# Two-layer conditioned encoder with attention branches, gated recurrence and expert retrieval

A Trainium2 kernel in Tile, and a series of changes to it. Each change is traced through the code, then its result is given.

The kernel runs two encoder layers over 256 tokens of width 1024 as a list of jobs, most of which multiply one 128-column weight block into a PSUM bank. Most weights are loaded into a three-slot `raw` ring and split on ScalarE and VectorE into `whi` and `wlo` tiles of eight chunks, and `prod` sums three TensorE products per chunk. While these jobs run, generators held in `Background` lanes trace attention pairs, differential heads, the recurrence and the top-k search between them. Tiles share slots by tag (`t1k`, `pts`, `e0`, `e1`, one tag per PSUM bank), and Tile orders each slot's next first write behind the readers of the earlier tile. `behind` adds further ordering for the splits, and `drain` ends all generators before a phase reuses their buffers.

## The inputs

The reference program's inputs, by name, type and shape:

~~~text
x: float32 [1, 256, 1024]
c: float32 [1, 1024]
w_ada: float32 [2, 1024, 6144]
b_ada: float32 [2, 6144]
w_in: float32 [2, 1024, 8960]
b_gate: float32 [2, 4096]
a_sink: float32 [2, 8]
b_rpb: float32 [2, 8, 15, 31]
c_lambda: float32 [2, 4, 64]
c_norm_g: float32 [2, 512]
d_conv_w: float32 [2, 4, 512]
d_conv_b: float32 [2, 512]
d_wa: float32 [2, 2, 8, 64, 64]
d_ba: float32 [2, 2, 512]
d_wx: float32 [2, 2, 8, 64, 64]
d_bx: float32 [2, 2, 512]
d_lam: float32 [2, 2, 512]
w_branch: float32 [2, 4, 512, 1024]
w_out: float32 [2, 1024, 1024]
ln_g: float32 [2, 2, 1024]
ln_b: float32 [2, 2, 1024]
p_wq: float32 [2, 1024, 2048]
p_subkeys: float32 [2, 8, 2, 128, 128]
p_u: float32 [2, 16384, 1024]
p_v: float32 [2, 16384, 1024]
~~~

## The kernel

This version passes the check below. Parts that the changes do not touch are left out, as marked.

~~~python
import math
from collections import deque
from contextlib import ExitStack
from itertools import cycle
import numpy as np
import concourse.bass as bass
import concourse.tile as tile
from concourse import mybir
F32 = mybir.dt.float32
F32R = mybir.dt.float32r
BF = mybir.dt.bfloat16
F16 = mybir.dt.float16
I32 = mybir.dt.int32
U32 = mybir.dt.uint32
AF = mybir.ActivationFunctionType
OP = mybir.AluOpType
AX = mybir.AxisListType.X
DEPTH, T, D = 2, 256, 1024
NC8 = 8
ALPHA = (2.0 * DEPTH) ** 0.25
EPS = 1e-5
NEG = -1e30
NAREA = 3
NCAND = 4 * 16 + 12 * 4
LATE = 320 + DEPTH * 384
VLAST = 3
GSCALE = 4096.0
P_BADA, P_BG, P_LNG, P_LNB = 0, 96, 160, 192
P_NG, P_CW, P_CB, P_BA, P_BX, P_LAM = 224, 232, 264, 272, 288, 304
NPRM = 320
C_ID, C_IOTA, C_COS, C_SIN, C_MASK = 0, 128, 256, 512, 768
NCST = 1216
AQ, AK, AV, BQ, BK, BV, CQ, CK, CV, DX, DG, GATE = 0, 4, 5, 6, 10, 14, 18, 22, 26, 30, 34, 38
ADA = [n for m in range(8) for n in (8 + m, m)] + list(range(16, 48))
class Background:
    def __init__(self, width):
        self.active, self.pending = [None] * width, deque()
    def add(self, make):
        self.pending.append(make)
# ... lines 40 to 49 left out
    def round(self):
        return any([self.step(i) is not None for i in range(len(self.active))])
# ... lines 52 to 59 left out
    def __init__(self, tc, engine):
        self.tc, self.engine = tc, engine
    def __getattr__(self, name):
        f = getattr(self.engine, name)
        return lambda *a, **k: self.tc.keep_in_program_order(f(*a, **k))
class Job:
    def __init__(self, src=None, mm=None, post=None, func=None, pre=None):
        self.src, self.mm, self.post, self.func, self.pre = src, mm, post, func, pre
        self.ready, self.hooks, self.area, self.split = False, [], False, None
def hybrid_encoder(tc, A, stop=None, dump=None):
    nc = tc.nc
    es = ExitStack()
    with es:
        pass
        pp = es.enter_context(tc.tile_pool(name="persist", bufs=1))
        big = es.enter_context(tc.tile_pool(name="big", bufs=1))
        hp = es.enter_context(tc.tile_pool(name="hp", bufs=1))
        st = es.enter_context(tc.tile_pool(name="stream", bufs=2))
        wk = es.enter_context(tc.tile_pool(name="work", bufs=2))
        dr = es.enter_context(tc.tile_pool(name="dram", bufs=1, space=bass.MemoryType.DRAM))
        ps = es.enter_context(tc.tile_pool(name="psum", bufs=1, space=bass.MemoryType.PSUM))
        _body(tc, nc, A, pp, big, hp, st, wk, ps, dr, stop, dump)
def _body(tc, nc, A, pp, big, hp, st, wk, ps, dr, stop, dump):
    V, S, PE = nc.vector, nc.scalar, nc.tensor
    VB, SB = InOrder(tc, V), InOrder(tc, S)
    def bank(k, shape, dt=F32, name="bk"):
        return ps.tile(shape, dt, name=f"{name}{k}", tag=f"k{k}")
    prm = pp.tile([128, NPRM], F32, name="prm")
    nc.sync.dma_start(prm, A["prm"])
    xd = dr.tile([128, NC8, T], F32, name="xd")
    mods = [pp.tile([128, 48], F32, name=f"mods{l}") for l in range(DEPTH)]
    sink = pp.tile([128, 16], F32, name="sink")
    lam = pp.tile([128, DEPTH], F32, name="lamv")
    cst = pp.tile([128, C_MASK], F32, name="cst")
    ident, iota = (cst[:, o:o + 128] for o in (C_ID, C_IOTA))
    cos, sin = cst[:, C_COS:C_COS + T], cst[:, C_SIN:C_SIN + T]
    mska = pp.tile([128, 2, 128], BF, name="mska")
    mskb = pp.tile([128, 64], BF, name="mskb")
    idbf = pp.tile([128, 128], BF, name="idbf")
    iota16 = pp.tile([128, 128], F16, name="iota16")
    ones = pp.tile([128, 1], F32, name="ones")
    sp2 = pp.tile([128, 16], F32, name="sp2")
    spn = pp.tile([128, 16], F32, name="spn")
    hba = pp.tile([128, 32], F32, name="hba")
    hbg = pp.tile([128, 64], F32, name="hbg")
    fold = pp.tile([128, 2, 2, NC8], F32, name="fold")
    opsc = pp.tile([128, NC8], F32, name="opsc")
    state = {"left": [], "leaving": []}
    def make_cact(parts=(0, 1)):
        if 0 in parts:
            one = wk.tile([1, 128], F32, name="onerow", tag="t1k", bufs=5)
            V.memset(one, 1.0)
            state["crow"] = one, []
            for k in range(2):
                c = wk.tile([1, 512], F32, name="crow", tag=f"e{k}", bufs=1)
                th = wk.tile([1, 512], F32, name="silu", tag="pts", bufs=2)
                S.dma_start(c, A["c"][:, k * 512:(k + 1) * 512])
                S.activation(th, c, AF.Tanh, scale=0.5)
                V.scalar_tensor_tensor(c, th, 1.0, c, op0=OP.add, op1=OP.mult)
                state["crow"][1].append(c)
        if 1 in parts:
            one, cs = state["crow"]
            cact = wk.tile([128, D], F32, name="cact", tag="cx", bufs=1)
            for k in range(2):
                p = bank(4 + k, [128, 512], name="cb")
                PE.matmul(p, one, cs[k], start=True, stop=True)
                S.activation(cact[:, k * 512:(k + 1) * 512], p, AF.Copy, scale=0.5)
            state["cact"] = cact
    make_cact()
    def late_setup():
        nc.sync.dma_start(cst, A["cst"][:, :C_MASK])
        late = state["raws"][:, NAREA * D:]
        tmp = late[:, :320]
        nc.sync.dma_start(tmp, A["cst"][:, C_MASK:])
        for t, n in ((sink, "a_sink"),):
            nc.sync.dma_start(t, bass.AP(tensor=A[n].tensor, offset=A[n].offset, ap=[[0, 128], [1, 16]]))
        V.tensor_copy(mska, tmp[:, :256].rearrange("p (a b) -> p a b", a=2))
        V.tensor_copy(mskb, tmp[:, 256:])
        V.tensor_copy(idbf, ident)
        V.tensor_copy(iota16, iota)
        V.memset(ones, 1.0)
        V.tensor_scalar(hba, prm[:, P_BA:P_BA + 32], 0.5, None, op0=OP.mult)
        V.tensor_scalar(hbg, prm[:, P_BG:P_BG + 64], 0.5, None, op0=OP.mult)
        lt = late[:, 320:320 + DEPTH * 256].rearrange("p (l a b d) -> p l a b d", l=DEPTH, a=2, b=2)
        nc.sync.dma_start(lt.rearrange("p l a b d -> p (l a b d)"),
                          bass.AP(tensor=A["c_lambda"].tensor, offset=A["c_lambda"].offset, ap=[[0, 128], [1, DEPTH * 256]]))
        d2 = late[:, 320 + DEPTH * 256:].rearrange("p (a d) -> p a d", d=64)
        V.tensor_tensor(d2, lt.rearrange("p l a b d -> p (l a) b d")[:, :, 0], lt.rearrange("p l a b d -> p (l a) b d")[:, :, 1], op=OP.mult)
        s4 = wk.tile([128, DEPTH, 2], F32, name="lams", tag="tiny")
        V.tensor_reduce(s4.rearrange("p l a -> p (l a)"), d2, AX, OP.add)
        e4 = wk.tile([128, DEPTH, 2], F32, name="lame", tag="tiny")
        S.activation(e4, s4, AF.Exp)
        for l in range(DEPTH):
            V.tensor_tensor(lam[:, l:l + 1], e4[:, l, 0:1], e4[:, l, 1:2], op=OP.subtract)
            V.tensor_scalar(lam[:, l:l + 1], lam[:, l:l + 1], 0.8 - 0.6 * math.exp(-0.3 * l), None, op0=OP.add)
        lm = prm[:, P_LAM:P_LAM + 16]
        w = wk.tile([128, 6, 16], F32, name="sp", tag="tiny")
        V.tensor_scalar(w[:, 0], lm, -1.0, None, op0=OP.mult)
        V.tensor_tensor(w[:, 1], w[:, 0], lm, op=OP.min)
        S.activation(w[:, 1], w[:, 1], AF.Exp)
        V.tensor_scalar(w[:, 2], w[:, 1], 2.0, None, op0=OP.add)
        V.reciprocal(w[:, 3], w[:, 2])
        V.tensor_tensor(w[:, 2], w[:, 1], w[:, 3], op=OP.mult)
        V.tensor_tensor(w[:, 3], w[:, 2], w[:, 2], op=OP.mult)
        V.tensor_scalar(w[:, 4], w[:, 3], 2.0 / 19, 2.0 / 17, op0=OP.mult, op1=OP.add)
        for k in (15, 13, 11, 9, 7, 5, 3, 1):
            V.tensor_tensor(w[:, 4], w[:, 4], w[:, 3], op=OP.mult)
            V.tensor_scalar(w[:, 4], w[:, 4], 2.0 / k, None, op0=OP.add)
        V.tensor_tensor(w[:, 4], w[:, 4], w[:, 2], op=OP.mult)
        V.scalar_tensor_tensor(w[:, 5], w[:, 0], 0.0, w[:, 4], op0=OP.max, op1=OP.add)
        V.tensor_scalar(sp2, w[:, 5], 2.0, None, op0=OP.mult)
        V.tensor_scalar(spn, w[:, 5], -4.0, None, op0=OP.mult)
    bgs = dict(attn=Background(2), tail=Background(1), lru=Background(1), small=Background(1), topk=Background(1))
    def drain():
        drain_small()
        drain_small()
        while any([b.round() for b in bgs.values()]):
            pass
    def drained(b):
        while b.round():
            pass
    def drain_small():
        for make in state["left"]:
            bgs["small"].add(make)
        state["left"], state["leaving"] = state["leaving"], []
        drained(bgs["small"])
    def split_hi(hi, src, scale=1.0):
        return S.activation(hi, src, AF.Copy, scale=scale)
    def split_lo(lo, src, hi):
        return V.tensor_tensor(lo, src, hi.bitcast(F32), op=OP.subtract)
    def prod(out, whi, wlo, xhi, xlo, n, start=True, stop=True):
        for c in range(n):
            PE.matmul(out, wlo(c), xhi(c), start=start and c == 0, stop=False)
            PE.matmul(out, whi(c), xlo(c), start=False, stop=False)
            PE.matmul(out, whi(c), xhi(c), start=False, stop=stop and c == n - 1)
# ... lines 195 to 206 left out
    def mains(ks):
        state["banks"] = cycle(ks)
    def main_bank(shape, name):
        return bank(next(state["banks"]), shape, name=name)
    def new_chunks(name):
        return big.tile([128, 8, T], F32, name=name, tag="gB2")
    def new_areas(tag, more=0):
        state["areas"] = big.tile([128, NAREA, 2, NC8, 128], F32R, name="areas", tag="gB0")
        state["raws"] = big.tile([128, NAREA * D + more], F32, name="raws", tag=tag)
    def area_load(i, j):
        nc.sync.dma_start(state["raws"][:, i * D:(i + 1) * D], j.src)
    def area_split(i, j):
        raw = state["raws"][:, i * D:(i + 1) * D].rearrange("p (c m) -> p c m", c=NC8)
        j.split = state["areas"][:, i, 0], state["areas"][:, i, 1]
        split_hi(j.split[0], raw)
        split_lo(j.split[1], raw, j.split[0])
    def behind(*ins):
        es = ExitStack()
        for i in ins:
            es.enter_context(tc.issue_after(i.ins))
        return es
    def new_h():
        hi = hp.tile([128, NC8, T], F32R, name="hhi", tag="hhi")
        lo = hp.tile([128, NC8, T], F32R, name="hlo", tag="hlo")
        return hi, lo
    def stats(r, m, direct):
        if m == 0:
            state["ss"] = wk.tile([128, 2, T], F32, name="lnss", tag="pts", bufs=2)
            state["rs"] = [r]
            S.activation(state["ss"][:, 1], r, AF.Square)
            return
        ss = state["ss"]
        sq = wk.tile([128, T], F32, name="sq", tag="t1k", bufs=5)
        S.activation(sq, r, AF.Square)
        if m < NC8 - direct:
            V.tensor_tensor(ss[:, 0], state["rs"][0], r, op=OP.add)
            state["rs"] = [ss[:, 0]]
        else:
            state["rs"].append(r)
        state["stats_end"] = V.tensor_tensor(ss[:, 1], ss[:, 1], sq, op=OP.add)
    def rsqrt(y, hv):
        w = wk.tile([128, 2, 2], F32, name="newton", tag="newton")
        V.tensor_scalar(w[:, 0].bitcast(I32), hv.bitcast(I32), -0.5, float(0x5f3759df - 2 ** 31 - 2 ** 22), op0=OP.mult, op1=OP.add)
        for k in range(3):
            for t in range(2):
                V.scalar_tensor_tensor(w[:, 1, t:t + 1], w[:, 0, t:t + 1], w[:, 0, t:t + 1], hv[:, t:t + 1], op0=OP.mult, op1=OP.mult)
            V.scalar_tensor_tensor(w[:, 0] if k < 2 else y, w[:, 1], 1.5, w[:, 0], op0=OP.subtract, op1=OP.mult)
    def bcast_col(out, col):
        PE.transpose(out, col.to_broadcast([128, 128]), ident)
    def norm(r, emit):
        with behind(state["stats_end"]):
            lows = split_his(nsplit + 1 + sum(j.area for j in srcs[nsplit:nsplit + NAREA]))
            half = NC8 // 2
            split_los([[a[:, :half] for a in x] for x in lows])
        stp = bank(7, [128, 2, 2], name="lnst")
        for i, xs in enumerate((state["rs"], [state["ss"][:, 1]])):
            for k, x in enumerate(xs):
                for t in range(2):
                    PE.matmul(stp[:, i, t:t + 1], x[:, t * 128:(t + 1) * 128], ones, start=i == k == t == 0, stop=k == len(xs) - 1,
                              skip_group_check=True)
        w = wk.tile([128, 4, 2], F32, name="lnw", tag="lnw")
        V.tensor_scalar(w[:, 0], stp[:, 0], -1.0 / D, None, op0=OP.mult)
        V.tensor_scalar(w[:, 1], stp[:, 1], 1.0 / D, EPS, op0=OP.mult, op1=OP.add)
        for t in range(2):
            V.scalar_tensor_tensor(w[:, 2, t:t + 1], w[:, 0, t:t + 1], w[:, 0, t:t + 1], w[:, 1, t:t + 1], op0=OP.mult, op1=OP.subtract)
        V.tensor_scalar(w[:, 3], w[:, 2], -0.5, EPS / 2, op0=OP.mult, op1=OP.max)
        rs = wk.tile([128, 2, 2], F32, name="rs", tag="rs")
        rsqrt(rs[:, 0], w[:, 3])
        with behind(V.tensor_tensor(rs[:, 1], w[:, 0], rs[:, 0], op=OP.mult)):
            split_los([[a[:, half:] for a in x] for x in lows])
        b = [bank(6 + i, [128, T], name="lnb") for i in range(2)]
        for i in range(2):
            for t in range(2):
                bcast_col(b[i][:, t * 128:(t + 1) * 128], rs[:, i, t:t + 1])
        for ms in ((0,), (1, 2), (3, 4), (5, 6), (7,)):
            for i, op in enumerate((OP.mult, OP.add)):
                for m in ms:
                    V.tensor_tensor(r[:, m], r[:, m], b[i], op=op)
            for m in ms:
                emit(m)
    def norm_to_h(r, hi, lo, sc, sh, g, b):
# ... lines 288 to 294 left out
        def emit(m):
            h = wk.tile([128, T], F32, name="hf", tag="t1k", bufs=5)
            S.activation(h, r[:, m], AF.Identity, scale=fold[:, 0, 0, m:m + 1], bias=fold[:, 0, 1, m:m + 1])
            marks["hi"] = split_hi(hi[:, m], h)
            marks["lo"] = split_lo(lo[:, m], h, hi[:, m])
        norm(r, emit)
        for m in range(NC8):
            S.activation(r[:, m], r[:, m], AF.Identity, scale=fold[:, 1, 0, m:m + 1], bias=fold[:, 1, 1, m:m + 1])
        S.dma_start(xd, r)
        state["behind"] = (marks["hi"], marks["lo"])
    jobs = []
    begin_areas = []
    def areas_of(js, before, n):
        for i, j in enumerate(js[:NAREA]):
            j.area = True
            before[n].hooks.append(lambda i=i, j=j: area_load(i, j))
            before[n + 1 + i].hooks.append(lambda i=i, j=j: area_split(i, j))
    def start_chunk(m):
# ... lines 313 to 318 left out
        h = wk.tile([128, T], F32, name="hf", tag="t1k", bufs=5)
# ... lines 320 to 322 left out
    def start_x():
        x = new_chunks("x0")
        new_areas("gB1", LATE)
        nc.sync.dma_start(x, A["x"])
        state["x"] = x
        state["ada"] = big.tile([128, 8, 2, D], F32, name="ada0", tag="gA")
        for m in range(NC8):
            ada_load(0, m, state["ada"][:, m])
            if m % 2 == 1 and m // 2 < NAREA:
                j = begin_areas[0][m // 2]
                area_load(m // 2, j)
                area_split(m // 2, j)
        load(NAREA + NRAW)
    def start_end():
        x = state["x"]
        S.activation(x, x, AF.Copy, scale=ALPHA)
        S.dma_start(xd, x)
    def layer(l):
        pv = lambda o, w=1: prm[:, o:o + w]
        def mix_begin():
            m = big.tile([128, 64, T], F32, name="mixA", tag="gA")
            state["m"] = m
            state["bh"] = (big.tile([128, 24, T], F32R, name="mixB0", tag="gB0"), big.tile([128, 8, T], F32R, name="mixB2", tag="gB2"))
            mains((0, 1, 5))
            mf = m.rearrange("p a b -> p (a b)")
            state["wblk"] = mf[:, 55 * 256:63 * 256].rearrange("p (k j) -> p k j", k=16)
            nc.sync.dma_start(state["wblk"], A["d_w"][l])
            state["dxp"] = mf[:, 34 * 256:34 * 256 + 4 * 260].rearrange("p (c t) -> p c t", c=4)
            V.memset(state["dxp"][:, :, 0:2], 0.0)
            V.memset(state["dxp"][:, :, 258:259], 0.0)
        def w_in_job(n, post):
            def mm(hi, lo):
                out = main_bank([128, T], name="main")
                state["out"] = out
                xh, xl = state["h"]
                prod(out, lambda c: hi[:, c], lambda c: lo[:, c], lambda c: xh[:, c], lambda c: xl[:, c], NC8)
                return out
            return Job(src=A["w_in"][l, n], mm=mm, post=post)
        def rope_post(n, slot, scale):
            def post(out):
                dst = state["m"][:, slot]
                rot = wk.tile([128, T], F32, name="ropet", tag="t1k", bufs=5)
                S.activation(dst, out, AF.Copy, scale=scale)
                for a, b in ((0, 32), (32, 0), (64, 96), (96, 64)):
                    nc.sync.dma_start(rot[a:a + 32], dst[b:b + 32])
                def gen(lane):
                    yield 0.0
                    V.tensor_tensor(dst, dst, cos, op=OP.mult)
                    V.tensor_tensor(rot, rot, sin, op=OP.mult)
                    V.tensor_tensor(dst, dst, rot, op=OP.add)
                state["leaving"].append(gen)
            return post
        def copy_post(slot, scale=1.0):
            def post(out):
                S.activation(state["m"][:, slot], out, AF.Copy, scale=scale)
            return post
        def v_post(dst):
            def post(out):
                raw = wk.tile([128, T], F32, name="vx", tag="t1k", bufs=5)
                S.activation(raw, out, AF.Copy)
                def gen(lane):
                    yield 0.0
                    p = bank(2, [128, 2, 128], name="vt")
                    for t in range(2):
                        PE.transpose(p[:, t], raw[:, t * 128:(t + 1) * 128], ident)
                    V.tensor_copy(dst(), p)
                state["leaving"].append(gen)
            return post
        def vdst(slot, n, k):
            def f():
                v = state["m"][:, slot:slot + n].rearrange("p a b -> p (a b)").rearrange("p (t e) -> p t e", t=2)
                return v[:, :, k * 128:(k + 1) * 128]
            return f
        def vtok(slot, n):
            return state["m"][:, slot:slot + n].rearrange("p a b -> p (a b)").rearrange("p (t e) -> p t e", t=2)
        def bchunk(a, k):
            k = 16 * a + k
            return state["bh"][0][:, k] if k < 24 else state["bh"][1][:, k - 24]
        def bsplit(src, k):
            split_hi(bchunk(0, k), src)
            split_lo(bchunk(1, k), src, bchunk(0, k))
        def to_keys(e, lane):
            pt = bank(3 + lane, [128, 2, T], name="pt")
            for t in range(2):
                for kc in range(2):
                    PE.transpose(pt[:, kc, t * 128:(t + 1) * 128], e[:, t, kc * 128:(kc + 1) * 128], ident)
            S.activation(e, pt, AF.Copy)
            return e
        def e_tile(lane, g):
            if lane == 0:
                return wk.tile([128, 2, T], F32, name="e", tag=f"e{g}", bufs=1)
            return wk.tile([128, 2, T], F32, name="e", tag="pts", bufs=2)
        def scores(s, q, k, pb, mask):
            for t in range(2):
                PE.matmul(s[:, t], q[pb:pb + 64, t * 128:(t + 1) * 128], k[pb:pb + 64], start=True, stop=mask is None)
                if mask is not None:
                    mask(s, t)
        def mask_a(s, t):
            PE.matmul(s[:, t, 128 * (1 - t):128 * (2 - t)], idbf, mska[:, t], start=False, stop=True)
        def mask_b(s, t):
            PE.matmul(s[:, t].rearrange("p (a b) -> p a b", a=4), idbf, mskb[:, None, :].to_broadcast([128, 4, 64]), start=False, stop=True)
        def pair(lane, branch, c):
            m = state["m"]
            o = bank(6 + lane, [128, T], name="o")
            vsl, pts = [], []
            for g in range(2):
                pb = 64 * g
                h = c + 4 * g if branch == 0 else 2 * c + g
                if branch == 0:
                    vsl.append(lambda kc, g=g: vtok(21, 1)[:, kc, 64 * g:64 * g + 64])
                else:
                    vsl.append(lambda kc, h=h: vtok(22, 4)[:, kc, 64 * h:64 * h + 64])
                s = bank(3 + lane, [128, 2, T], name="s")
                if branch == 0:
                    scores(s, m[:, c], m[:, 4], pb, mask_a)
                else:
                    scores(s, m[:, 5 + c], m[:, 9 + c], pb, mask_b)
                w = wk.tile([128, 5, 2], F32, name="aw", tag=f"aw{lane}", bufs=2)
                e = e_tile(lane, g)
                if branch == 0:
                    V.tensor_reduce(w[:, 0], s, AX, OP.max)
                    V.tensor_scalar(w[:, 1], w[:, 0], sink[:, 8 * l + h:8 * l + h + 1], -1.0, op0=OP.max, op1=OP.mult)
                    for t in range(2):
                        S.activation(e[:, t], s[:, t], AF.Exp, bias=w[:, 1, t:t + 1], accum_out=w[:, 2, t:t + 1])
                    S.activation(w[:, 3], w[:, 1], AF.Exp, bias=sink[:, 8 * l + h:8 * l + h + 1])
                else:
                    for t in range(2):
                        V.tensor_tensor_reduce(out=e[:, t], in0=s[:, t], in1=state["bias"][:, t, h], scale=1.0, scalar=-3e38,
                                               op0=OP.add, op1=OP.max, accum_out=w[:, 0, t:t + 1])
                    V.tensor_scalar(w[:, 1], w[:, 0], -1.0, None, op0=OP.mult)
                    for t in range(2):
                        S.activation(e[:, t], e[:, t], AF.Exp, bias=w[:, 1, t:t + 1], accum_out=w[:, 2, t:t + 1])
                yield 1.0
                if branch == 0:
                    V.tensor_tensor(w[:, 2], w[:, 2], w[:, 3], op=OP.add)
                V.reciprocal(w[:, 4], w[:, 2])
                for t in range(2):
                    V.tensor_scalar(e[:, t], e[:, t], w[:, 4, t:t + 1], None, op0=OP.mult)
                yield 0.6
                yield 0.0
                if branch:
                    yield 0.0
                pts.append(to_keys(e, lane))
                yield 0.9
            for kc in range(2):
                for g in range(2):
                    PE.matmul(o[64 * g:64 * g + 64], vsl[g](kc), pts[g][:, kc], start=kc == 0, stop=kc == 1)
            bsplit(o, 4 * branch + c)
        def load_bias():
            b = state["m"][:, 39:55].rearrange("p a b -> p (a b)").rearrange("p (t h k) -> p t h k", h=8, t=2)
            state["bias"] = b
            for t in range(2):
                nc.sync.dma_start(b[:, t].rearrange("p h k -> p (h k)"), A["rpb"][l, t])
        def head_c(lane, c):
            m = state["m"]
            e = []
            w = wk.tile([128, 2, 5, 2], F32, name="cw", tag="cw", bufs=2)
            s = [bank(3 + g, [128, 2, T], name="s") for g in range(2)]
            q, k = m[:, 13 + c], m[:, 17 + c]
            for t in range(2):
                for g in range(2):
                    p = slice(64 * g, 64 * g + 64)
                    PE.matmul(s[g][:, t], q[p, t * 128:(t + 1) * 128], k[p], start=True, stop=True)
            for g in range(2):
                V.tensor_reduce(w[:, g, 0], s[g], AX, OP.max)
                V.tensor_scalar(w[:, g, 1], w[:, g, 0], -1.0, None, op0=OP.mult)
                e.append(e_tile(c % 2, g))
                for t in range(2):
                    S.activation(e[g][:, t], s[g][:, t], AF.Exp, bias=w[:, g, 1, t:t + 1], accum_out=w[:, g, 2, t:t + 1])
            yield 1.8
            V.reciprocal(w[:, :, 4], w[:, :, 2])
            V.tensor_scalar(w[:, 1, 4], w[:, 1, 4], lam[:, l:l + 1], -1.0, op0=OP.mult, op1=OP.mult)
            for t in range(2):
                V.tensor_scalar(e[1][:, t], e[1][:, t], w[:, 1, 4, t:t + 1], None, op0=OP.mult)
                V.scalar_tensor_tensor(e[0][:, t], e[0][:, t], w[:, 0, 4, t:t + 1], e[1][:, t], op0=OP.mult, op1=OP.add)
# ... lines 498 to 500 left out
            def tail(lane):
                yield 0.0
                o = bank(6 + c % 2, [128, T], name="oc")
                for kc in range(2):
                    PE.matmul(o, vtok(26, 4)[:, kc, 128 * c:128 * c + 128], pts[:, kc], start=kc == 0, stop=kc == 1)
                od = m[:, 13 + c]
                S.activation(od, o, AF.Copy)
                sq = wk.tile([128, T], F32, name="sqc", tag="t1k", bufs=5)
                S.activation(sq, o, AF.Square)
                yield 0.7
                stc = bank(2, [128, 2], name="stc")
                for t in range(2):
                    PE.matmul(stc[:, t:t + 1], sq[:, t * 128:(t + 1) * 128], ones, start=True, stop=True)
                ms = wk.tile([128, 2, 2], F32, name="msc", tag="cms", bufs=2)
                V.tensor_scalar(ms[:, 0], stc, 0.5 / 128, EPS / 2, op0=OP.mult, op1=OP.add)
                rsqrt(ms[:, 1], ms[:, 0])
                yield 1.0
                yield 0.0
                rb = bank(2, [128, T], name="rbc")
                for t in range(2):
                    bcast_col(rb[:, t * 128:(t + 1) * 128], ms[:, 1, t:t + 1])
                ng = wk.tile([128, 1], F32, name="ngc", tag="cng", bufs=2)
# ... lines 523 to 571 left out
            def dxpost(out, c=c):
                S.activation(state["dxp"][:, c, 2:2 + T], out, AF.Copy)
# ... lines 574 to 581 left out
        def a_ready():
            for c in range(4):
                bgs["attn"].add(lambda lane, c=c: pair(lane, 0, c))
# ... lines 585 to 595 left out
                def b_ready():
                    drained(bgs["lru"])
                    load_bias()
                    for c in range(4):
                        bgs["attn"].add(lambda lane, c=c: pair(lane, 1, c))
# ... lines 601 to 606 left out
        def gate_post(k):
            def post(out):
                S.activation(state["gt"][:, k], out, AF.Tanh, scale=0.5, bias=hbg[:, 32 * l + k:32 * l + k + 1])
            return post
        def gates_begin():
            state["gt"] = big.tile([128, 32, T], F32, name="mixG", tag="gB1")
# ... lines 613 to 618 left out
                    def heads(lane):
                        for c in range(4):
                            yield from head_c(lane, c)
                            yield 0.0
                    bgs["attn"].add(heads)
                jobs.append(Job(func=c_ready))
        def merge_begin():
            drain()
            state["mx"] = new_h()
            state["r"] = state["m"][:, 5:13]
            nc.sync.dma_start(state["r"], xd)
        jobs.append(Job(func=merge_begin))
        def branch_job(m, half):
# ... lines 632 to 638 left out
            def post(out):
                gt = state["gt"].rearrange("p (b m) t -> p b m t", m=NC8)[:, 2 * half:2 * half + 2, m]
                tag = "pts" if half else f"e{m % 2}"
                t = wk.tile([128, 2, T], F32, name="gm", tag=tag, bufs=2 if half else 1)
                V.scalar_tensor_tensor(t, gt, 1.0, out, op0=OP.add, op1=OP.mult)
                if half == 0:
                    state["acc"] = t
                else:
                    V.tensor_tensor(t, t, state["acc"], op=OP.add)
                    acc = wk.tile([128, T], F32, name="gacc", tag="t1k", bufs=5)
                    V.tensor_tensor(acc, t[:, 0], t[:, 1], op=OP.add)
                    xh, xl = state["mx"]
                    split_hi(xh[:, m], acc, scale=0.5)
                    V.scalar_tensor_tensor(xl[:, m], acc, 0.5, xh[:, m].bitcast(F32), op0=OP.mult, op1=OP.subtract)
# ... lines 653 to 656 left out
        def stage(i):
            buf = state["m"][:, 55:63].rearrange("p (a b) c -> p a (b c)", a=2)
            ada_load(l, 8 + i // 2, buf, i % 2)
        def staged(i):
            buf = state["m"][:, 55:63].rearrange("p (a b) c -> p a (b c)", a=2)
            ada_sum(l, 8 + i // 2, buf, (i % 2,))
# ... lines 663 to 666 left out
        def out_begin():
            new_areas("gB1")
            sk = new_chunks("subk").rearrange("p a (b c) -> p (a b) c", b=2)
            nc.sync.dma_start(sk, A["subk"][l])
            state["sk"] = sk
        def out_job(m):
            def mm(hi, lo):
                out = main_bank([128, T], name="main")
                xh, xl = state["mx"]
                prod(out, lambda c: hi[:, c], lambda c: lo[:, c], lambda c: xh[:, c], lambda c: xl[:, c], NC8)
                return out
            def post(out):
                r = state["r"][:, m]
                V.scalar_tensor_tensor(r, out, mods[l][:, 16 + m:17 + m], r, op0=OP.mult, op1=OP.add)
                stats(r, m, 1)
# ... lines 682 to 688 left out
        def ln1():
            state["h"] = new_h()
            hi, lo = state["h"]
            norm_to_h(state["r"], hi, lo, mods[l][:, 32:40], mods[l][:, 24:32],
                      pv(P_LNG + 16 * l, 8), pv(P_LNB + 16 * l, 8))
        jobs.append(Job(func=ln1))
        def peer_begin():
            mains((0, 1, 5))
            state["GA"] = big.tile([128, 64, T], F32, name="GA", tag="gA")
            tk = big.tile([128, 8192], F32, name="topk", tag="gB1")
# ... lines 699 to 723 left out
            ijg = wk.tile([128, 4, T, 2], F16, name="ijg", tag="cx", bufs=1)
# ... lines 725 to 742 left out
            def gen(lane):
                tk = state["tk"]
                yield 0.0
                sp = bank(2, [128, 2, 128], name="ssc")
                for t in range(2):
                    PE.matmul(sp[:, t], q[:, t * 128:(t + 1) * 128], state["sk"][:, k], start=True, stop=True)
                s = tk["s"][k]
                S.activation(s, sp, AF.Copy)
                def top(lane):
                    top16([(s[:, t], tk["sv"][t][:, k], tk["si"][:, 16 * t + k], tk["rep"][t]) for t in range(2)])
                    yield 2.05
                bgs["topk"].add(top)
            return gen
        def select_gen():
# ... lines 757 to 785 left out
            sm = wk.tile([128, 2, 16], F32, name="gsum", tag="tiny")
# ... lines 787 to 825 left out
        def weights_gen():
            NB = 4
# ... lines 828 to 830 left out
            def onehots(t0):
                a = wk.tile([128, 2, NB, 128], F16, name="oha", tag=f"e{t0 // NB % 2}", bufs=1)
                b = wk.tile([128, NB, 128], F16, name="ohb", tag="pts", bufs=2)
# ... lines 834 to 838 left out
            state["GB0"] = big.tile([128, 24, T], F32, name="GB0", tag="gB0")
            state["GB2"] = big.tile([128, 8, T], F32, name="GB2", tag="gB2")
            state["GB1"] = big.tile([128, 32, T], F32, name="GB1", tag="gB1")
# ... lines 842 to 868 left out
        def topk_all(lane):
            yield from select_gen()
            yield from weights_gen()
        def wq_job(k):
            def mm(hi, lo):
                out = main_bank([128, T], name="main")
                xh, xl = state["h"]
                prod(out, lambda c: hi[:, c], lambda c: lo[:, c], lambda c: xh[:, c], lambda c: xl[:, c], NC8)
                return out
            def post(out):
                q = wk.tile([128, T], F32, name="qf", tag="t1k", bufs=5)
                S.activation(q, out, AF.Copy)
                state["leaving"].append(scores_gen(k, q))
                if k == 15:
                    drain_small()
                    drain_small()
                    bgs["topk"].add(topk_all)
# ... lines 886 to 889 left out
        def u_job(j):
            def mm(hi, lo):
                out = main_bank([128, T], name="main")
                xh, xl = state["h"]
                prod(out, lambda c: hi[:, c], lambda c: lo[:, c], lambda c: xh[:, c], lambda c: xl[:, c], NC8)
                return out
            def post(out):
                while j >= 64 and state["GB0"] is None:
                    bgs["topk"].step(0)
                dst = slots(j, j + 1)[0][:, 0]
                n = state["tok"]
                if n:
                    t = wk.tile([128, T], F32, name="gel", tag="t1k", bufs=5)
                    S.activation(t[:, :n], out[:, :n], AF.Gelu_apprx_tanh)
                    if n < T:
                        S.activation(dst[:, n:], out[:, n:], AF.Gelu_apprx_tanh)
                    V.tensor_tensor(dst[:, :n], dst[:, :n], t[:, :n], op=OP.mult)
                else:
                    S.activation(dst, out, AF.Gelu_apprx_tanh)
                state["jc"] = j + 1
# ... lines 910 to 912 left out
        def v_begin():
            drain()
            state["acc4"] = [bank(k, [128, 2, T], name="vacc") for k in range(4)]
        jobs.append(Job(func=v_begin))
        def v_job(j):
            def pre():
                src = slots(j, j + 1)[0][:, 0]
                tag = ("e0", "e1", "pts", "pts")[j % 4]
                w = wk.tile([128, 2, T], F32R, name="wv", tag=tag, bufs=2 if tag == "pts" else 1)
# ... lines 922 to 924 left out
            def three(m, hi, lo, wh, wl, first, last):
                o = state["acc4"][m // 2][:, m % 2]
                PE.matmul(o, hi[:, m], wl, start=first and m % 2 == 0, stop=False, skip_group_check=True)
                PE.matmul(o, lo[:, m], wh, start=False, stop=False, skip_group_check=True)
                PE.matmul(o, hi[:, m], wh, start=False, stop=last, skip_group_check=True)
# ... lines 930 to 941 left out
        def load_r():
            r = new_chunks("r2")
            new_areas("gA")
            nc.sync.dma_start(r, xd)
            state["r"] = r
        vjobs = []
        todo = [(l, 20 + i) for i in range(4)] + ([(l + 1, i) for i in range(8)] if l + 1 < DEPTH else [])
        def vstage(i, k):
            if k == 0:
                state["ada", i % 2] = hp.tile([128, 2, D], F32, name="adav", tag=("hhi", "hlo")[i % 2])
            ada_load(*todo[i], state["ada", i % 2], k)
# ... lines 953 to 965 left out
        def ln2():
            r = state["r"]
            gq = wk.tile([128, NC8], F32, name="gq", tag="gq", bufs=1)
# ... lines 969 to 979 left out
                def emit(m):
                    S.activation(r[:, m], r[:, m], AF.Identity, scale=g[:, m:m + 1], bias=b[:, m:m + 1])
                    nc.sync.dma_start(A["out"][:, m], r[:, m])
# ... lines 983 to 1000 left out
    NRAW, LOOK = 3, 2
    def load(n):
        nonlocal nload
        while nload < min(n, len(srcs)):
            j = srcs[nload]
            if not j.area:
                j.raw = st.tile([128, NC8, 128], F32, name="raw", tag="raw", bufs=NRAW)
                state["load"] = nc.sync.dma_start(j.raw.rearrange("p a b -> p (a b)"), j.src)
            nload += 1
    def split_his(n):
        nonlocal nsplit
        lows = []
        while nsplit < min(n, len(srcs)):
            j = srcs[nsplit]
            if not j.area:
                load(nsplit + 1)
                hi = st.tile([128, NC8, 128], F32R, name="whi", tag="whi", bufs=LOOK + 1)
                lo = st.tile([128, NC8, 128], F32R, name="wlo", tag="wlo", bufs=LOOK + 1)
                split_hi(hi, j.raw)
                lows.append((lo, j.raw, hi))
                j.split = (hi, lo)
            nsplit += 1
        return lows
    def split_los(lows):
        for x in lows:
            split_lo(*x)
        ahead = 0
        n = nsplit
        while ahead < NRAW and n < len(srcs):
            ahead += not srcs[n].area
            n += 1
        load(n)
# ... lines 1033 to 1035 left out
    for i, j in enumerate(jobs):
# ... lines 1037 to 1049 left out
        if nxt.pre is not None:
            nxt.pre()
            nxt.ready = True
        with behind(*state.get("behind", ())):
            lows = split_his(k + 1 + LOOK)
            if lows:
                state["behind"] = ()
        hi, lo = j.split
        for f in j.hooks:
# ... lines 1059 to 1061 left out
        over = bgs["topk"].run(1.6 - over)
        split_los(lows)
        out = j.mm(hi, lo)
        if j.post is not None:
            last = lambda p=j.post, o=out: p(o)
        k += 1
    if last is not None:
        last()
    if dump is not None:
        dump(state)
def _consts():
    ident = np.eye(128, dtype=np.float32)
    iota = np.broadcast_to(np.arange(128, dtype=np.float32), (128, 128))
    inv = (1.0 / (np.float32(10000.0) ** (np.arange(0, 64, 2, dtype=np.float32) / np.float32(64)))).astype(np.float32)
    ang = np.arange(T, dtype=np.float32)[:, None] * inv[None, :]
    p = np.arange(128)
    cos = np.cos(ang).astype(np.float32)[:, p % 32].T
    sin = np.sin(ang).astype(np.float32)[:, p % 32].T * np.where(p % 64 < 32, -1.0, 1.0).astype(np.float32)[:, None]
    q, k = np.arange(128)[:, None], np.arange(128)[None, :]
    ma = np.concatenate([np.where(k <= q, 0.0, NEG), np.where(k >= q, 0.0, NEG)], axis=1).astype(np.float32)
    qc, kc = q % 64, np.arange(64)[None, :]
    c0 = np.clip(qc - 8, 0, 48)
    mb = np.where((kc >= c0) & (kc < c0 + 16), 0.0, NEG).astype(np.float32)
    return np.ascontiguousarray(np.concatenate([ident, iota, cos, sin, ma, mb], axis=1).astype(np.float32))
def _cols(a, n):
    return a.reshape(-1, n, 128).transpose(2, 0, 1).reshape(128, -1)
def _blocks(w):
    L, K, N = w.shape
    return np.ascontiguousarray(w.reshape(L, K // 128, 128, N // 128, 128).transpose(0, 3, 2, 1, 4)).reshape(L, N // 128, 128, K)
def layout(i):
    i = {k: np.asarray(v) for k, v in i.items()}
    heads = [c + 4 * g for c in range(4) for g in range(2)]
    o = {}
    o["x"] = np.ascontiguousarray(i["x"][0].T.reshape(8, 128, T).transpose(1, 0, 2))
    o["c"] = np.ascontiguousarray(i["c"])
    o["prm"] = np.ascontiguousarray(np.concatenate([
        _cols(i["b_ada"], 48), _cols(i["b_gate"], 32), _cols(i["ln_g"], 8), _cols(i["ln_b"], 8),
        _cols(i["c_norm_g"], 4), _cols(i["d_conv_w"], 4), _cols(i["d_conv_b"], 4),
        _cols(i["d_ba"], 4), _cols(i["d_bx"], 4), _cols(i["d_lam"], 4)], axis=1))
    o["cst"] = _consts()
    o["a_sink"] = np.ascontiguousarray(i["a_sink"])
    o["c_lambda"] = np.ascontiguousarray(i["c_lambda"])
    a = i["w_ada"].transpose(0, 2, 1).reshape(DEPTH, 48, 128, D)[:, ADA].reshape(DEPTH, 24, 2, 128, D)
    o["w_ada"] = np.ascontiguousarray(a.transpose(0, 1, 3, 2, 4)).reshape(DEPTH, 24, 128, 2 * D)
    w = i["w_in"]
    wa = w[:, :, :512].reshape(DEPTH, D, 8, 64)[:, :, heads].reshape(DEPTH, D, 512)
    o["w_in"] = _blocks(np.concatenate([wa, w[:, :, 512:]], axis=2))
    z = np.zeros((DEPTH, 128, 2, 2, 4, 128), np.float32)
    for k, n in enumerate(("d_wa", "d_wx")):
        b = i[n].reshape(DEPTH, 2, 4, 2, 64, 64)
# ... lines 1112 to 1114 left out
    r = np.pad(i["b_rpb"], ((0, 0), (0, 0), (0, 0), (48, 48)))
    r = np.stack([r[:, :, 7 - q:11 - q] for q in range(4)], axis=1)
    r = np.stack([r[..., 63 - q:127 - q] for q in range(64)], axis=2)
    o["rpb"] = np.ascontiguousarray(r).reshape(DEPTH, 2, 128, 8 * T)
    b = i["w_branch"]
    ba = b[:, :1].reshape(DEPTH, 1, 8, 64, D)[:, :, heads].reshape(DEPTH, 1, 512, D)
    b = np.concatenate([ba, b[:, 1:]], axis=1)
    b = b.reshape(DEPTH, 2, 8, 128, 8, 128).transpose(0, 4, 1, 3, 2, 5)
    o["w_br"] = np.ascontiguousarray(b).reshape(DEPTH, 8, 2, 128, D)
    o["w_out"] = _blocks(i["w_out"])
    o["p_wq"] = _blocks(i["p_wq"])
# ... lines 1126 to 1129 left out
def kernel(**inputs):
# ... lines 1131 to 1134 left out
    aps = {n: nc.dram_tensor(f"in_{n}", a.shape, mybir.dt.from_np(a.dtype), kind="ExternalInput").ap() for n, a in arrays.items()}
    aps["out"] = nc.dram_tensor("out_x", (128, NC8, T), F32, kind="ExternalOutput").ap()
# ... lines 1137 to 1142 left out
~~~

## The check

Each version is built for the chip and then run in the instruction-level simulator with its race detector on. The run must end, and the outputs must be finite and agree with the reference within bounds. A version can fail by a data race (a PSUM bank conflict among them), a semaphore race, a deadlock, NaN or inf, wrong values, a read of memory that it has not written, or a refusal by the build. The simulator fills memory that was never written with NaN and refuses most reads of bytes that still belong to an earlier tile. Tile gives a tile its slot at its first write; tiles of one tag take their slots in the order in which the code first writes them, while other ready work may be reordered; a deadlock over slots is found when the kernel is built.

## Change 1, to the kernel above

This one passes the check and is taken as given; a later change starts from it.

~~~diff
--- before.py
+++ after.py
@@ -255,9 +255,7 @@
         PE.transpose(out, col.to_broadcast([128, 128]), ident)
     def norm(r, emit):
         with behind(state["stats_end"]):
-            lows = split_his(nsplit + 1 + sum(j.area for j in srcs[nsplit:nsplit + NAREA]))
-            half = NC8 // 2
-            split_los([[a[:, :half] for a in x] for x in lows])
+            split_los(split_his(nsplit + 1 + sum(j.area for j in srcs[nsplit:nsplit + NAREA])))
         stp = bank(7, [128, 2, 2], name="lnst")
         for i, xs in enumerate((state["rs"], [state["ss"][:, 1]])):
             for k, x in enumerate(xs):
~~~

## Change 2, to the kernel above

This one passes the check and is taken as given; some later changes start from it.

~~~diff
--- before.py
+++ after.py
@@ -460,8 +460,6 @@
                     V.tensor_scalar(e[:, t], e[:, t], w[:, 4, t:t + 1], None, op0=OP.mult)
                 yield 0.6
                 yield 0.0
-                if branch:
-                    yield 0.0
                 pts.append(to_keys(e, lane))
                 yield 0.9
             for kc in range(2):
~~~

## Change 3, on top of change 2

~~~diff
--- before.py
+++ after.py
@@ -28,7 +28,7 @@
 P_BADA, P_BG, P_LNG, P_LNB = 0, 96, 160, 192
 P_NG, P_CW, P_CB, P_BA, P_BX, P_LAM = 224, 232, 264, 272, 288, 304
 NPRM = 320
-C_ID, C_IOTA, C_COS, C_SIN, C_MASK = 0, 128, 256, 512, 768
+C_ID, C_PERM, C_IOTA, C_COS, C_SIN, C_MA, C_MB = 0, 128, 256, 384, 640, 896, 1152
 NCST = 1216
 AQ, AK, AV, BQ, BK, BV, CQ, CK, CV, DX, DG, GATE = 0, 4, 5, 6, 10, 14, 18, 22, 26, 30, 34, 38
 ADA = [n for m in range(8) for n in (8 + m, m)] + list(range(16, 48))
@@ -90,8 +90,8 @@
     mods = [pp.tile([128, 48], F32, name=f"mods{l}") for l in range(DEPTH)]
     sink = pp.tile([128, 16], F32, name="sink")
     lam = pp.tile([128, DEPTH], F32, name="lamv")
-    cst = pp.tile([128, C_MASK], F32, name="cst")
-    ident, iota = (cst[:, o:o + 128] for o in (C_ID, C_IOTA))
+    cst = pp.tile([128, 896], F32, name="cst")
+    ident, perm, iota = (cst[:, o:o + 128] for o in (C_ID, C_PERM, C_IOTA))
     cos, sin = cst[:, C_COS:C_COS + T], cst[:, C_SIN:C_SIN + T]
     mska = pp.tile([128, 2, 128], BF, name="mska")
     mskb = pp.tile([128, 64], BF, name="mskb")
@@ -127,10 +127,10 @@
             state["cact"] = cact
     make_cact()
     def late_setup():
-        nc.sync.dma_start(cst, A["cst"][:, :C_MASK])
+        nc.sync.dma_start(cst, A["cst"][:, :896])
         late = state["raws"][:, NAREA * D:]
         tmp = late[:, :320]
-        nc.sync.dma_start(tmp, A["cst"][:, C_MASK:])
+        nc.sync.dma_start(tmp, A["cst"][:, 896:])
         for t, n in ((sink, "a_sink"),):
             nc.sync.dma_start(t, bass.AP(tensor=A[n].tensor, offset=A[n].offset, ap=[[0, 128], [1, 16]]))
         V.tensor_copy(mska, tmp[:, :256].rearrange("p (a b) -> p a b", a=2))
@@ -272,8 +272,7 @@
         V.tensor_scalar(w[:, 3], w[:, 2], -0.5, EPS / 2, op0=OP.mult, op1=OP.max)
         rs = wk.tile([128, 2, 2], F32, name="rs", tag="rs")
         rsqrt(rs[:, 0], w[:, 3])
-        with behind(V.tensor_tensor(rs[:, 1], w[:, 0], rs[:, 0], op=OP.mult)):
-            split_los([[a[:, half:] for a in x] for x in lows])
+        V.tensor_tensor(rs[:, 1], w[:, 0], rs[:, 0], op=OP.mult)
         b = [bank(6 + i, [128, T], name="lnb") for i in range(2)]
         for i in range(2):
             for t in range(2):
@@ -360,16 +359,17 @@
             return Job(src=A["w_in"][l, n], mm=mm, post=post)
         def rope_post(n, slot, scale):
             def post(out):
-                dst = state["m"][:, slot]
-                rot = wk.tile([128, T], F32, name="ropet", tag="t1k", bufs=5)
-                S.activation(dst, out, AF.Copy, scale=scale)
-                for a, b in ((0, 32), (32, 0), (64, 96), (96, 64)):
-                    nc.sync.dma_start(rot[a:a + 32], dst[b:b + 32])
+                raw = wk.tile([128, T], F32, name="ropex", tag="t1k", bufs=5)
+                S.activation(raw, out, AF.Copy, scale=scale)
                 def gen(lane):
                     yield 0.0
-                    V.tensor_tensor(dst, dst, cos, op=OP.mult)
-                    V.tensor_tensor(rot, rot, sin, op=OP.mult)
-                    V.tensor_tensor(dst, dst, rot, op=OP.add)
+                    rot = bank(2, [128, T], name="rot")
+                    PE.matmul(rot, perm, raw, start=True, stop=True)
+                    dst = state["m"][:, slot]
+                    V.tensor_tensor(dst, raw, cos, op=OP.mult)
+                    t2 = wk.tile([128, T], F32, name="ropet", tag="t1k", bufs=5)
+                    V.tensor_tensor(t2, rot, sin, op=OP.mult)
+                    V.tensor_tensor(dst, dst, t2, op=OP.add)
                 state["leaving"].append(gen)
             return post
         def copy_post(slot, scale=1.0):
@@ -475,18 +475,14 @@
             m = state["m"]
             e = []
             w = wk.tile([128, 2, 5, 2], F32, name="cw", tag="cw", bufs=2)
-            s = [bank(3 + g, [128, 2, T], name="s") for g in range(2)]
-            q, k = m[:, 13 + c], m[:, 17 + c]
-            for t in range(2):
-                for g in range(2):
-                    p = slice(64 * g, 64 * g + 64)
-                    PE.matmul(s[g][:, t], q[p, t * 128:(t + 1) * 128], k[p], start=True, stop=True)
             for g in range(2):
-                V.tensor_reduce(w[:, g, 0], s[g], AX, OP.max)
+                s = bank(3 + g, [128, 2, T], name="s")
+                scores(s, m[:, 13 + c], m[:, 17 + c], 64 * g, None)
+                V.tensor_reduce(w[:, g, 0], s, AX, OP.max)
                 V.tensor_scalar(w[:, g, 1], w[:, g, 0], -1.0, None, op0=OP.mult)
                 e.append(e_tile(c % 2, g))
                 for t in range(2):
-                    S.activation(e[g][:, t], s[g][:, t], AF.Exp, bias=w[:, g, 1, t:t + 1], accum_out=w[:, g, 2, t:t + 1])
+                    S.activation(e[g][:, t], s[:, t], AF.Exp, bias=w[:, g, 1, t:t + 1], accum_out=w[:, g, 2, t:t + 1])
             yield 1.8
             V.reciprocal(w[:, :, 4], w[:, :, 2])
             V.tensor_scalar(w[:, 1, 4], w[:, 1, 4], lam[:, l:l + 1], -1.0, op0=OP.mult, op1=OP.mult)
@@ -1069,6 +1065,9 @@
         dump(state)
 def _consts():
     ident = np.eye(128, dtype=np.float32)
+    perm = np.zeros((128, 128), np.float32)
+    for m in range(128):
+        perm[m + 32 if m % 64 < 32 else m - 32, m] = 1.0
     iota = np.broadcast_to(np.arange(128, dtype=np.float32), (128, 128))
     inv = (1.0 / (np.float32(10000.0) ** (np.arange(0, 64, 2, dtype=np.float32) / np.float32(64)))).astype(np.float32)
     ang = np.arange(T, dtype=np.float32)[:, None] * inv[None, :]
@@ -1080,7 +1079,7 @@
     qc, kc = q % 64, np.arange(64)[None, :]
     c0 = np.clip(qc - 8, 0, 48)
     mb = np.where((kc >= c0) & (kc < c0 + 16), 0.0, NEG).astype(np.float32)
-    return np.ascontiguousarray(np.concatenate([ident, iota, cos, sin, ma, mb], axis=1).astype(np.float32))
+    return np.ascontiguousarray(np.concatenate([ident, perm, iota, cos, sin, ma, mb], axis=1).astype(np.float32))
 def _cols(a, n):
     return a.reshape(-1, n, 128).transpose(2, 0, 1).reshape(128, -1)
 def _blocks(w):
~~~

Rope rotation moves from four DMAs to a `perm` matmul in bank 2 with constants re-laid, `norm` loses its second-half `split_los`, and `head_c` computes scores one `g` at a time. Two things are to be checked: whether chunks 4 to 7 of each `wlo` tile split in `norm` are written before `prod` reads them, and whether the `cst` column offsets match the order in `_consts`.

`split_his` takes `lo` as `[128, NC8, 128]`, returns `(lo, j.raw, hi)`, sets `j.split` and advances `nsplit` past the job. `half` is 4, and the one `split_los` left in `norm` receives `a[:, :half]`, so VectorE writes chunks 0 to 3. Only the deleted call on `a[:, half:]` wrote chunks 4 to 7. The job loop cannot supply them, because its `split_his(k + 1 + LOOK)` starts at `nsplit`.

When such a job runs, `prod` walks `c` from 0 to 7. At `c` = 4, `PE.matmul(out, wlo(c), xhi(c), ...)` reads chunks that this tile never wrote. Tag `wlo` has `LOOK + 1` = 3 slots, filled by earlier jobs, so those bytes still belong to an earlier `wlo` tile.

In `_consts` the widths 128, 128, 128, 256, 256, 256 and 64 start at 0, 128, 256, 384, 640, 896 and 1152. `cst` takes the first 896 columns and `tmp` the last 320, so the constants agree. The `wlo` read is refused; a chip would add another weight's residues.

Verdict: it reads memory that it has not written, or goes out of bounds.

Result: the version read memory that it had not written, or went out of bounds.

~~~text
RuntimeError: Attempt to read data for sbuf tensor wlo_4302 (id: 461) accessed memory that's potentially conflicting with
  - wlo_4118 (line 1012, 
~~~

## Change 4, on top of change 1

~~~diff
--- before.py
+++ after.py
@@ -270,8 +270,7 @@
         V.tensor_scalar(w[:, 3], w[:, 2], -0.5, EPS / 2, op0=OP.mult, op1=OP.max)
         rs = wk.tile([128, 2, 2], F32, name="rs", tag="rs")
         rsqrt(rs[:, 0], w[:, 3])
-        with behind(V.tensor_tensor(rs[:, 1], w[:, 0], rs[:, 0], op=OP.mult)):
-            split_los([[a[:, half:] for a in x] for x in lows])
+        V.tensor_tensor(rs[:, 1], w[:, 0], rs[:, 0], op=OP.mult)
         b = [bank(6 + i, [128, T], name="lnb") for i in range(2)]
         for i in range(2):
             for t in range(2):
@@ -458,8 +457,6 @@
                     V.tensor_scalar(e[:, t], e[:, t], w[:, 4, t:t + 1], None, op0=OP.mult)
                 yield 0.6
                 yield 0.0
-                if branch:
-                    yield 0.0
                 pts.append(to_keys(e, lane))
                 yield 0.9
             for kc in range(2):
@@ -475,18 +472,14 @@
             m = state["m"]
             e = []
             w = wk.tile([128, 2, 5, 2], F32, name="cw", tag="cw", bufs=2)
-            s = [bank(3 + g, [128, 2, T], name="s") for g in range(2)]
-            q, k = m[:, 13 + c], m[:, 17 + c]
-            for t in range(2):
-                for g in range(2):
-                    p = slice(64 * g, 64 * g + 64)
-                    PE.matmul(s[g][:, t], q[p, t * 128:(t + 1) * 128], k[p], start=True, stop=True)
             for g in range(2):
-                V.tensor_reduce(w[:, g, 0], s[g], AX, OP.max)
+                s = bank(3 + g, [128, 2, T], name="s")
+                scores(s, m[:, 13 + c], m[:, 17 + c], 64 * g, None)
+                V.tensor_reduce(w[:, g, 0], s, AX, OP.max)
                 V.tensor_scalar(w[:, g, 1], w[:, g, 0], -1.0, None, op0=OP.mult)
                 e.append(e_tile(c % 2, g))
                 for t in range(2):
-                    S.activation(e[g][:, t], s[g][:, t], AF.Exp, bias=w[:, g, 1, t:t + 1], accum_out=w[:, g, 2, t:t + 1])
+                    S.activation(e[g][:, t], s[:, t], AF.Exp, bias=w[:, g, 1, t:t + 1], accum_out=w[:, g, 2, t:t + 1])
             yield 1.8
             V.reciprocal(w[:, :, 4], w[:, :, 2])
             V.tensor_scalar(w[:, 1, 4], w[:, 1, 4], lam[:, l:l + 1], -1.0, op0=OP.mult, op1=OP.mult)
~~~

The trailing `split_los` in `norm` is removed, branch 1 of `pair` loses a yield, and `head_c` takes and consumes its score banks one `g` at a time. Two things are to be checked: whether the one `split_los` call left in `norm` covers every chunk of each `wlo` tile, and whether each `s` in bank `3 + g` is free of its previous tile's readers when `scores` writes it.

The remaining call is `split_los(split_his(...))`, and the triples reach `split_lo` without a slice. `lo`, `j.raw` and `hi` are each `[128, NC8, 128]`, so one VectorE subtraction writes chunks 0 to 7, all that `prod` reads. The deleted line held the last uses of `lows` and `half` in `norm`.

In `head_c`, `g` 0 takes bank 3 and `g` 1 takes bank 4. `s` is 2 × 256 fp32, or 2,048 bytes, one whole bank. `scores` writes both halves; `V.tensor_reduce` and two `AF.Exp` activations read them before the loop moves on and before `yield 1.8`. The Trainium skill's PSUM page states that a starting matmul clears written-bits, not data, so the finished `t` = 0 half survives the start for `t` = 1.

`pair` reads its `s` out before `yield 1.0`, and `to_keys` fills and copies `pt` in one call. Thus neither is waiting for a reader at a yield, including the deleted one. `scores` is traced after those readers, and Tile makes its write wait for them.

Verdict: it passes the check.

Result: the version passed the check.

## Change 5, on top of change 2

~~~diff
--- before.py
+++ after.py
@@ -272,8 +272,7 @@
         V.tensor_scalar(w[:, 3], w[:, 2], -0.5, EPS / 2, op0=OP.mult, op1=OP.max)
         rs = wk.tile([128, 2, 2], F32, name="rs", tag="rs")
         rsqrt(rs[:, 0], w[:, 3])
-        with behind(V.tensor_tensor(rs[:, 1], w[:, 0], rs[:, 0], op=OP.mult)):
-            split_los([[a[:, half:] for a in x] for x in lows])
+        V.tensor_tensor(rs[:, 1], w[:, 0], rs[:, 0], op=OP.mult)
         b = [bank(6 + i, [128, T], name="lnb") for i in range(2)]
         for i in range(2):
             for t in range(2):
~~~

In `norm`, the `split_los` call on the `half:` slices and its `behind` block are removed, while the multiply into `rs[:, 1]` stays. Two things are to be checked: whether chunks 4 to 7 of every `wlo` tile split in `norm` are written before `prod` reads them, and whether the one remaining `split_los` call still issues, through `load`, the `raw` loads that later jobs need.

In `norm`, `split_his` asks for one job more than the area jobs among the next three, so at least one ring job gets a `wlo` tile while jobs remain. Its `hi` is written whole. `half` is 4, and `split_los([[a[:, :half] for a in x] for x in lows])` subtracts into chunks 0 to 3 only. Chunks 4 to 7 now have no writer: `j.split` is set and `nsplit` has moved past the job, so the loop never splits it again.

The job's `prod` runs `c` over `NC8` = 8. Its first matmul at `c` = 4 takes `wlo(c)` as an operand. The tag's `LOOK + 1` = 3 slots were used by earlier jobs, so those columns still belong to an earlier `wlo` tile.

The loads are intact. `split_los` counts three ring jobs beyond `nsplit` and calls `load(n)`; `nsplit` did not change between the two former calls, so the second found the same `n` already loaded. The read at chunk 4 is refused, and on a chip the sum would take another weight's residues.

Verdict: it reads memory that it has not written, or goes out of bounds.

Result: the version read memory that it had not written, or went out of bounds.

~~~text
RuntimeError: Attempt to read data for sbuf tensor wlo_4315 (id: 448) accessed memory that's potentially conflicting with
  - wlo_4131 (line 1015, 
~~~
